# State-space, gated, pooled and feed-forward network over 256 tokens

A Trainium2 kernel in Tile, and a series of changes to it. Each change is traced through the code, then its result is given.

The kernel runs a state-space stage in `s5`, then `main` runs a gated unit, a convolutional feed-forward, a pooling stage, a second feed-forward and the output. The weights in `self.pieces` are streamed by DMA into `self.st` and split on ScalarE and VectorE into a high and a low part, held in `self.ring` except for the first low part, and TensorE forms each product with them from three matmuls into PSUM tiles, of tag "mm" except for the first gated tile. Each of the 16 output tiles is evacuated by the generator `sums`, which stores `ym[:, i]` and gathers the squares and cross terms of the tiles in `acc`, except those of the last one, which stay in `self.last_q`. `norms` totals these across partitions with `self.ones`, takes an inverse root by Newton steps and spreads it to `bc`, and `chain` or the final loop applies it to `ym` and `x`. The framework derives the semaphores between engines from the tile accesses, and the code's own order of generators in `fins` decides what is traced when.

## The inputs

The reference program's inputs, by name, type and shape:

~~~text
x: float32 [1, 256, 2048]
c: float32 [1, 2048]
ctx: float32 [1, 256, 2048]
c_ctx: float32 [2048]
ada_w: float32 [2, 2048, 12288]
ada_b: float32 [2, 12288]
norm_g: float32 [2, 4, 2048]
s5_lam_re: float32 [1, 2, 128, 64]
s5_lam_im: float32 [1, 2, 128, 64]
s5_log_step: float32 [1, 2, 128]
s5_b_re: float32 [1, 2, 128, 64, 16]
s5_b_im: float32 [1, 2, 128, 64, 16]
s5_c_re: float32 [1, 2, 128, 16, 64]
s5_c_im: float32 [1, 2, 128, 16, 64]
s5_d: float32 [1, 2048]
s5_glu_w: float32 [1, 2048, 4096]
pool_w: float32 [1, 4, 512, 512]
pool_scale: float32 [1, 2048]
ffn_up: float32 [2, 2048, 11264]
ffn_conv: float32 [2, 3, 11264]
ffn_conv_b: float32 [2, 11264]
ffn_down: float32 [2, 5632, 2048]
~~~

## The kernel

This version passes the check below. Parts that the changes do not touch are left out, as marked.

~~~python
import concourse.bass as bass
from concourse import mybir
F16 = mybir.dt.float16
F32 = mybir.dt.float32
I32 = mybir.dt.int32
AF = mybir.ActivationFunctionType
OP = mybir.AluOpType
PSUM = bass.MemoryType.PSUM
DRAM = bass.MemoryType.DRAM
P = 128
NT = 16
SEQ = 256
NG = 128
HG = 64
NFF = 44
WS = 128.0
EPS = 1e-6
MAGIC = 12582912.0
C_ID, C_BO, C_ON, C_MK, C_SEL, C_E = 0, 128, 256, 384, 400, 408
C_N = C_E + 1024
Q_AB, Q_NG, Q_CB, Q_PS, Q_D, Q_C = 0, 192, 320, 496, 512, 528
Q_N = Q_C + 32
ORDER = """
# ... lines 24 to 37 left out
class Net:
    def __init__(self, tc, A):
        self.tc, self.nc, self.A = tc, tc.nc, A
    def tt(self, out, a, b, op):
        self.nc.vector.tensor_tensor(out=out, in0=a, in1=b, op=op)
    def mul(self, out, a, b):
        self.tt(out, a, b, OP.mult)
    def add(self, out, a, b):
        self.tt(out, a, b, OP.add)
    def sub(self, out, a, b):
        self.tt(out, a, b, OP.subtract)
    def ts(self, out, a, s1, op0, s2=None, op1=None):
        if op1 is None:
            self.nc.vector.tensor_scalar(out, a, s1, None, op0)
        else:
            self.nc.vector.tensor_scalar(out, a, s1, s2, op0, op1)
    def stt(self, out, a, s, b, op0, op1):
        self.nc.vector.scalar_tensor_tensor(out, a, s, b, op0, op1)
    def act(self, out, a, f, scale=1.0, bias=0.0):
        if isinstance(bias, float) and bias == 0.0:
            self.nc.scalar.activation(out, a, f, scale=scale)
        else:
            self.nc.scalar.activation(out, a, f, bias=bias, scale=scale)
    def copy(self, out, a, scale=1.0):
        self.act(out, a, AF.Copy, scale)
    def mm(self, out, l, r, start, stop):
        self.nc.tensor.matmul(out, l, r, start=start, stop=stop)
    def rsqrt(self, y, a, t):
        yi = y.bitcast(I32)
        ti = t.bitcast(I32)
        self.ts(ti, a.bitcast(I32), 1, OP.logical_shift_right)
        self.ts(yi, ti, -1.0, OP.mult, 1597463007.0, OP.add)
        for _ in range(3):
            self.stt(t, y, -0.5, y, OP.mult, OP.mult)
            self.mul(t, t, a)
            self.stt(y, t, 1.5, y, OP.add, OP.mult)
# ... lines 74 to 171 left out
    PART = (
# ... lines 173 to 177 left out
    def units(self):
        for i, (m, c0, n) in enumerate(self.PART[:8]):
            kn = 2048 // n
            for k in range(0, NT, kn):
                yield i, k, kn
    def feed(self, n=1):
        for _ in range(n):
            if self.todo:
                self.feed1()
    def feed1(self):
# ... lines 188 to 197 left out
        if k0 == 0:
            self.gv = self.mst.tile([P, nq], F32, tag="sm", name=f"gv{part}")
# ... lines 200 to 210 left out
    def finish(self):
# ... lines 212 to 218 left out
        rows = self.small.tile([P, nq], F32, tag="rows", name=f"rows{i}")
        self.copy(rows, self.gv)
        pc = self.mst.tile([P, nb, 8], F32, tag="bc", name=f"gc{i}")
# ... lines 222 to 225 left out
        pv = self.small.tile([P, 2, 4, nb], F32, tag="pcs", name=f"pcs{i}")
# ... lines 227 to 249 left out
    def load(self):
        q = self.loaded
        if q < len(self.pieces):
            self.loaded += 1
            self.nc.sync.dma_start(self.st[q % 3][:, : self.pieces[q].shape[-1]], self.pieces[q])
    def parts(self, q):
        n = self.pieces[q].shape[-1]
        hi, lo = self.ring[q % 4]
        return self.st[q % 3][:, :n], hi[:, :n], (lo if q else self.low0)[:, :n]
    def high(self, p):
        while self.highs <= p and self.highs < len(self.pieces):
            w, hi, lo = self.parts(self.highs)
            self.highs += 1
            self.copy(hi, w, WS)
    def ensure(self, p):
        while self.lows <= p and self.lows < len(self.pieces):
            self.high(self.lows)
            w, hi, lo = self.parts(self.lows)
            self.lows += 1
            self.stt(lo, w, WS, hi, OP.mult, OP.subtract)
            self.load()
    def take(self):
        self.piece += 1
        return self.parts(self.piece - 1)[1:]
    def prods(self, ps, hi, lo, vh, vl, first, last):
        self.mm(ps, hi, vh, first, False)
        self.mm(ps, hi, vl, False, False)
        self.mm(ps, lo, vh, False, last)
    def half_pair(self, ps, k0):
        hi, lo = (t.rearrange("p (k v n) -> p k v n", k=8, v=2) for t in self.take())
        for v in range(2):
            for k in range(8):
                self.prods(ps[v], hi[:, k, v], lo[:, k, v], self.uh(k0 + k), self.ul(k0 + k), k0 + k == 0, k0 + k == NT - 1)
    def uh(self, k):
        return self.zh[k // 8][:, k % 8]
    def ul(self, k):
        return self.zl[k // 8][:, k % 8]
    def glu0(self):
        self.pg0 = [self.mst.tile([P, SEQ], F32, tag=tg, name=f"pg0_{tg}") for tg in ("sm", "bc")]
        self.half_pair(self.pg0, 0)
    def run(self):
# ... lines 291 to 295 left out
        with tc.tile_pool(name="const", bufs=1) as cp, tc.tile_pool(name="mst", bufs=1, space=PSUM) as self.mst, tc.manual_schedule():
            self.con = cp.tile([P, C_E], F32, name="con")
            self.par = cp.tile([P, Q_N], F32, name="par")
            self.cpad = cp.tile([P, NT, 32], F32, name="cpad")
            self.mod = cp.tile([P, 12, 2, NT], F32, name="mod")
            self.Z = cp.tile([P, 4096], F32, name="Z")
            self.st = [cp.tile([P, 2048], F32, name=f"st{i}") for i in range(4)]
            self.G = cp.tile([P, 12288], F32, name="G")
            self.XW = cp.tile([P, 8192], F32, name="XW")
            self.X, self.WL = self.XW[:, 0:4096], self.XW[:, 4096:8192]
            self.Y = cp.tile([P, 4160], F32, name="Y")
            self.WH = cp.tile([P, 4096], F32, name="WH")
# ... lines 308 to 313 left out
            sg = cp.tile([P, NT, 2], F32, name="sg")
# ... lines 315 to 322 left out
    def s5(self):
        tc, nc, A = self.tc, self.nc, self.A
        con, par = self.con, self.par
        with tc.tile_pool(name="s5c", bufs=1) as cp, tc.tile_pool(name="tb", bufs=2) as tb, tc.tile_pool(
            name="small", bufs=1
        ) as self.small, tc.tile_pool(name="s5y", bufs=1, space=PSUM) as pp, tc.tile_pool(name="s5tr", bufs=2, space=PSUM) as ptr:
# ... lines 329 to 331 left out
            Z = [self.Z[:, i * 2048 : (i + 1) * 2048] for i in range(2)]
            U = self.Y.rearrange("p (g k) -> p g k", k=64)
            Bb = self.WH[:, 0:3072].rearrange("p (v x) -> p v x", v=3)
            TA = self.WH[:, 3072:4032].rearrange("p (k v g) -> p k v g", k=5, v=3)
            QX = cp.tile([P, 3, 8, HG], F32, name="QX")
            QY = self.st[3][:, 0:1536].rearrange("p (v s g) -> p v s g", v=3, s=8)
            QO = cp.tile([P, 3, 8, HG], F32, name="QO")
            ab = cp.tile([P, 2, NG], F32, name="ab")
            fr = cp.tile([P, 3, NG], F32, name="fr")
            rst = cp.tile([P, 2, 32], F32, name="rst")
            ck = cp.tile([P, 4, HG], F32, name="ck")
            gsc = cp.tile([P, 4, 4], F32, name="gsc")
# ... lines 344 to 355 left out
            def pos_lo(x):
                v = x.rearrange("p g (r j) -> p (g r) j", j=8)
                self.add(v, v, pos[:, 0:256][:, :, None].to_broadcast([P, 256, 8]))
            def pos_hi(x, tab):
                v = x.rearrange("p g (r j) -> p g r j", j=8)
                self.add(v, v, tab.rearrange("p (g x) -> p g x", g=64)[:, :, None, :].to_broadcast([P, 64, 4, 8]))
            def stats(x, v):
                st = ptr.tile([P, 16, 32], F32, tag="tr", name=f"st{v}")
                for h in range(2):
                    sq = e[4 + h].rearrange("p (g k) -> p g k", k=32)
                    self.act(sq, x[:, h * 64 : (h + 1) * 64], AF.Square)
                    for k in range(4):
                        self.mm(st, con[:, C_BO : C_BO + 128], sq[:, k * 16 : (k + 1) * 16], h == 0 and k == 0, h == 1 and k == 3)
                return st
            def stats2(sts):
                a = self.small.tile([P, 2, 32], F32, name="ra")
                t = self.small.tile([P, 2, 32], F32, name="rt")
                for v in range(2):
                    nc.vector.tensor_reduce(a[:, v], sts[v].rearrange("p g k -> p k g"), mybir.AxisListType.X, OP.add)
                self.ts(a, a, EPS, OP.add)
                self.rsqrt(rst, a, t)
            def rbc(v):
                return rst[:, v][:, None, :].to_broadcast([P, 64, 32])
# ... lines 379 to 382 left out
            def disc1():
                yield from self.exp(dt, ls, w[:, 3], w[:, 4])
                self.mul(th, li, dt)
                self.mul(w[:, 7], lr, dt)
            def disc2():
                gens = [
                    self.sincos(ab[:, 1], ab[:, 0], th, w[:, 3], w[:, 4], w[:, 5], w[:, 6]),
                    self.exp(mg, w[:, 7], v3[:, 0], v3[:, 1]),
                ]
                while gens:
                    for g in list(gens):
                        if next(g, 0) == 0:
                            gens.remove(g)
                    yield 1
# ... lines 397 to 414 left out
            def bdiff(g0, g1):
                b = Bb[:, :, g0 * 16 : g1 * 16]
                self.sub(b[:, 0], b[:, 2], b[:, 1])
# ... lines 418 to 434 left out
            def powers(h, pw):
                t = tb.tile([P, 2, 4, HG], F32, tag="t", name=f"pt{h}")
# ... lines 437 to 453 left out
            def q_b(QB, pf):
                self.copy(QB[0:64], pf[0:64, :, ::-1])
                self.copy(QB[64:128], pf[64:128])
            def q_o(pw):
                self.copy(QO[0:64], pw[0:64, 1:4])
                self.copy(QO[64:128], pw[64:128, 1:4, ::-1])
            def q_a(pw):
                self.ts(TA[:, 0, 0:2], pw[:, 0:2, 7], 0.0, OP.add)
                t = self.small.tile([P, 2, HG], F32, name="qat", tag="sc1")
                for k in range(5):
                    if k < 4:
                        re, im = TA[:, k, 0], TA[:, k, 1]
                        self.mul(t[:, 0], re, re)
                        self.mul(t[:, 1], im, im)
                        self.stt(TA[:, k + 1, 1], re, 2.0, im, OP.mult, OP.mult)
                        self.sub(TA[:, k + 1, 0], t[:, 0], t[:, 1])
                    self.ts(TA[:, k, 2], TA[:, k, 1], -1.0, OP.mult)
            def gsc4(q, r, l):
                return q[:, r, :, l : l + 8].rearrange("p s g -> p g s")[:, :, :, None].to_broadcast([P, 8, 8, 16])
            def c_load(h, b):
                t = self.small.tile([P, 2, 8, 16], F32, name=f"cb{h}_{b}", tag="cb", bufs=3)
                nc.gpsimd.dma_start(t, A["c"][h * 8 + b])
                self.cb[h, b] = t
# ... lines 477 to 479 left out
            def b_ops(h, b, QB, Bk, Bt):
# ... lines 481 to 483 left out
                Cz = self.small.tile([P, 4, 2, 2, 32], F32, name=f"Cz{h}_{b}", tag="Cz", bufs=2)
# ... lines 485 to 500 left out
            def b_turn(h, b):
                bk, bt, Cz = self.bp.pop((h, b))
                for r in range(2):
                    ps = ptr.tile([P, 8, 128], F32, tag="tr", name=f"pb{h}_{b}_{r}")
# ... lines 505 to 508 left out
                lg = ptr.tile([P, 2, 512], F32, tag="tr", name=f"lg{h}_{b}")
# ... lines 510 to 521 left out
                L = lag[b]
                self.copy(L[:, 7:15].rearrange("p s c -> p (s c)"), lg[:, 1, 0:128])
                self.copy(L[:, 0:7].rearrange("p s c -> p (s c)"), lg[:, 0, 0:112])
                dm = self.small.tile([P, 2, 16], F32, name=f"dm{h}_{b}", tag="dm", bufs=2)
# ... lines 526 to 530 left out
            def s_unit(h, b, Bt):
                bt = Bt.rearrange("p (g r x) -> p g r x", g=8, r=2)
                ps = ptr.tile([P, 8, 2, 64], F32, tag="tr", name=f"pS{h}_{b}")
# ... lines 534 to 541 left out
            def tree(ga, gb):
                n, st = 16, 2
                ng = gb - ga
                for lev in range(5):
# ... lines 546 to 548 left out
                    A_ = TA[:, lev, 0, ga:gb][:, None, None, :].to_broadcast([P, n, 2, ng])
                    B_ = TA[:, lev, 1:3, ga:gb][:, None].to_broadcast([P, n, 2, ng])
                    t = [tb.tile([P, n, 2, ng], F32, tag="t", name=f"tr{self.nst}_{i}") for i in range(2)]
# ... lines 552 to 561 left out
            def scan():
                A_ = TA[:, 0, 0][:, None, :].to_broadcast([P, 2, HG])
                for k in range(31):
                    H = Sl[:, k]
                    t1 = self.small.tile([P, 2, HG], F32, name=f"sc1_{self.nst}", tag="sc1")
                    t2 = self.small.tile([P, 2, HG], F32, name=f"sc2_{self.nst}", tag="sc2")
                    self.nst += 1
                    self.mul(t1, A_, H)
                    self.mul(t2, TA[:, 0, 1:3], H[:, ::-1])
                    self.add(t1, t1, Sl[:, k + 1])
                    self.add(Sl[:, k + 1], t1, t2)
                    yield 1
            def o_view(b):
                k = b % 3
                return self.G[:, k * 3072 : (k + 1) * 3072].rearrange("p (v g s c) -> p v g s c", v=3, g=8, s=8)
            Mm = [self.X[:, i * 1024 : (i + 1) * 1024] for i in range(4)] + [e[4][:, 1024:2048]]
            Hm = [QX.rearrange("p v s g -> p (v s g)")[:, i * 768 : (i + 1) * 768].rearrange("p (g v k) -> p g v k", g=8, v=3) for i in range(2)]
            def c_ops(h, b):
                cb = self.cb.pop((h, b))
                cd = self.small.tile([P, 8, 16], F32, name=f"cd{h}_{b}", tag="cd", bufs=2)
                O = o_view(b)
                l = b * 8
                def k(r):
                    c = cd if r == 0 else cb[:, r - 1]
                    self.mul(O[:, r], c[:, :, None, :].to_broadcast([P, 8, 8, 16]), gsc4(QO, r, l))
# ... lines 587 to 592 left out
            def m_turn(h, b):
                L = lag[b].rearrange("p s c -> p (s c)")
                ps = ptr.tile([P, 8, 128], F32, tag="tr", name=f"pm{h}_{b}")
                for t in range(8):
                    nc.tensor.transpose(ps[:, t], L[:, (7 - t) * 16 : (7 - t) * 16 + 128], self.ident)
                self.copy(Mm[b % 5].rearrange("p (g t c) -> p t g c", g=8, t=8), ps.rearrange("p t (g c) -> p t g c", g=8))
            def hist(b):
                Hs = Hm[b % 2]
                l = b * 8
                self.copy(Hs[0:64, :, 1:3], Sl[0:64, :, :, l : l + 8].rearrange("p k r g -> p g r k"))
                self.copy(Hs[64:128, :, 1:3], Sl[64:128, ::-1, :, l : l + 8].rearrange("p k r g -> p g r k"))
                nc.gpsimd.tensor_tensor(out=Hs[:, :, 0], in0=Hs[:, :, 1], in1=Hs[:, :, 2], op=OP.add)
            def y_unit(h, b):
                if b % 4 == 0:
                    self.yt[h, b // 4] = pp.tile([P, 1024], F32, tag="y", name=f"y{h}_{b}")
# ... lines 608 to 620 left out
            def y_out(J):
                z = tb.tile([P, 8, 8, 16], F32, tag="t", name=f"gz{J}")
                self.act(z, self.yt[J // 2, J % 2].rearrange("p (g s c) -> p s g c", g=8, s=8), AF.Gelu_apprx_tanh)
                yield 1
                ps = ptr.tile([P, 8, 4, 32], F32, tag="tr", name=f"pz{J}")
# ... lines 626 to 632 left out
            def columns(J, es):
                c = slice(4 * J, 4 * J + 4)
                for v in range(2):
                    self.stt(gsc[:, 2 * v], self.mod[:, 1, v, c], 1.0, par[:, Q_NG + 4 * J : Q_NG + 4 * J + 4], OP.add, OP.mult)
                    self.ts(gsc[:, 2 * v + 1], self.mod[:, 0, v, c], 0.0, OP.add)
                pk = ptr.tile([P, 8, 4, 4], F32, tag="tr", name=f"pk{J}")
                for g in range(8):
                    self.mm(pk[:, g], es[:, g], gsc, True, True)
                j = 32 * (J % 2)
                self.copy(ck[:, :, j : j + 32].rearrange("p v (g q) -> p v g q", g=8), pk.rearrange("p g v q -> p v g q"))
            def mod_of(h, g0, g1, v):
                t = slice(32 * (1 - v), 32 * (1 - v) + 32)
                out = U[:, g0:g1, t]
                return out, rx[:, g0:g1] if h and v == 0 else out
            def modulate(h, j, v):
                s = slice(32 * j, 32 * j + 32)
                out, src = mod_of(h, 32 * j, 32 * j + 32, v)
                c = lambda i: ck[:, 2 * v + i, s][:, :, None].to_broadcast([P, 32, 32])
                mid = src if h else out
                self.mul(mid, src, c(0))
                yield 1
                self.add(out, mid, c(1))
            def scaled(b0, b1):
                s = slice(b0 * 8, b1 * 8)
                self.mul(U[:, s, 32:64], xr[:, s], rst[:, 1][:, None, :].to_broadcast([P, (b1 - b0) * 8, 32]))
                yield 1
                self.mul(U[:, s, 0:32], cx[:, s], rst[:, 0][:, None, :].to_broadcast([P, (b1 - b0) * 8, 32]))
# ... lines 660 to 662 left out
            def inputs():
                self.mul(U[:, 0:HG, 0:32], rc, rbc(0))
                yield 1
                pos_hi(rx, tab)
                yield 1
                self.mul(rx, rx, rbc(1))
            def es_load():
                es[1] = tb.tile([P, 8, 128], F32, tag="t", name="es1")
                nc.gpsimd.dma_start(es[1], A["con"][:, C_E:].rearrange("p (g x) -> p g x", g=8))
            self.yt = {}
            pw = [pview(e[3]), pview(Z[1])]
            pf = [QO, QX]
            QB = [QX, QY]
# ... lines 676 to 678 left out
            def st(v):
                sts[v] = stats((cx, xr)[v], v)
            ops = {
# ... lines 682 to 687 left out
                "lB": lambda: nc.sync.dma_start(Bb[:, 1:3], A["b"][1]),
                "lc": lambda: nc.gpsimd.dma_start(rc, A["cck"][:, HG:, :]),
                "lx": lambda: nc.gpsimd.dma_start(rx, A["xck"][:, HG:, :]),
                "lt": lambda: nc.gpsimd.dma_start(tab, A["pck"][:, 256:]),
                "le": es_load,
                "sc": lambda: st(0),
# ... lines 694 to 734 left out
            steps = (s.split("*") for s in ORDER.split())
            for tok in (s[0] for s in steps for _ in range(int(s[1]) if len(s) > 1 else 1)):
                if tok in live:
                    if next(live[tok], 0) == 0:
# ... lines 739 to 741 left out
                if hasattr(r, "__next__"):
                    live[tok] = r
                    next(r)
            assert not any(next(r, 0) for r in live.values())
            self.feed(-self.unit % 16)
            self.finish()
    def main(self):
        tc, nc, A = self.tc, self.nc, self.A
        par, con = self.par, self.con
        with tc.tile_pool(name="m1", bufs=1) as mp, tc.tile_pool(name="tm", bufs=2) as tm, tc.tile_pool(
            name="mps", bufs=6, space=PSUM
        ) as mps:
            mst = self.mst
            x = self.X.rearrange("p (k t) -> p k t", t=SEQ)
            ym = self.Y[:, 0:4096].rearrange("p (k t) -> p k t", t=SEQ)
            ghi, glo = (self.G[:, i * 5632 : (i + 1) * 5632].bitcast(F16).rearrange("p (k t) -> p k t", t=SEQ) for i in range(2))
            acc = self.G[:, 11264:12288].rearrange("p (v t) -> p v t", v=4)
            gac = mp.tile([P, 1024], F32, name="gac")
            ring_a = [self.st[3], mp.tile([P, 2048], F32, name="ra")]
            vec = mp.tile([P, 3, NT], F32, name="vec")
            cvs = mp.tile([P, 2, 3, 88], F32, name="cvs")
            pcm = self.G[:, 11264 : 11264 + 8 * 4 + 8 * 64]
            load, high, ensure, take, prods, uh, ul = self.load, self.high, self.ensure, self.take, self.prods, self.uh, self.ul
            uf = self.Z.rearrange("p (k t) -> p k t", t=SEQ)
            cvf = cvs.rearrange("p l w t -> p (l w t)")
            nc.gpsimd.dma_start(pcm, A["pcm"])
            nc.gpsimd.dma_start(cvf, A["cv"])
            nc.gpsimd.dma_start(x, A["xcm"])
            def position():
                self.add(
                    x[:, 0:8].rearrange("p i (r c) -> p (i r) c", c=64),
                    x[:, 0:8].rearrange("p i (r c) -> p (i r) c", c=64),
                    pcm[:, 0:32][:, :, None].to_broadcast([P, 32, 64]),
                )
                self.add(
                    x[:, 8:16].rearrange("p i (r c) -> p i r c", c=64),
                    x[:, 8:16].rearrange("p i (r c) -> p i r c", c=64),
                    pcm[:, 32:].rearrange("p (i c) -> p i c", i=8)[:, :, None, :].to_broadcast([P, 8, 4, 64]),
                )
                self.ts(cvf, cvf, 1.0 / WS, OP.mult)
            def gate(l, n, m, s):
                q = Q_NG + (l * 4 + n) * 16
                self.stt(vec[:, 0], self.mod[:, l * 6 + m, 0], s, par[:, q : q + 16], OP.mult, OP.mult)
            def scale(l, n, m):
                q = Q_NG + (l * 4 + n) * 16
                self.stt(vec[:, 1], self.mod[:, l * 6 + m, 0], 1.0, par[:, q : q + 16], OP.add, OP.mult)
            late = []
            self.hold = False
            pick = mp.tile([P, 2, 32], F32, name="pick")
            nc.gpsimd.memset(pick, 0.0)
            for r in range(2):
                nc.gpsimd.memset(pick[:, r, r : r + 1], 1.0)
            def gemv_out(m, q):
                yield 1
                self.hold = False
                if q == 0:
                    self.gr = mst.tile([P, 272], F32, tag="sm", name=f"gm{m}")
                gr = self.gr
                for j in range(4):
                    self.mm(gr[32 * j : 32 * j + 32, 0:256], pick[:, q], gac[:, j * 256 : j * 256 + 256], q == 0, q == 1)
                if q == 0:
                    return
                yield 1
                rows = tm.tile([P, 256], F32, tag="sg", name=f"gr{m}")
                self.copy(rows, gr[:, 0:256])
                yield 1
                for b in range(2):
                    self.mm(gr[:, 256 + 8 * b : 264 + 8 * b], rows[:, b * 128 : b * 128 + 128], con[:, C_SEL : C_SEL + 8], True, True)
                yield 1
                ps = gr[:, 256:272].rearrange("p (b r q) -> p r q b", b=2, r=2)
# ... lines 812 to 814 left out
            def gemv():
                base = self.unit
                todo = [(m, q, k) for m in range(self.have + 1, 12) for q in range(2) for k in range(0, NT, 2)]
                def load(u):
                    if u < len(todo):
                        nc.sync.dma_start(ring_a[u % 2], A["ada"][base + u])
# ... lines 821 to 823 left out
                for u, (m, q, k0) in enumerate(todo):
                    w = ring_a[u % 2].rearrange("p (k n) -> p k n", k=2)
                    for k in range(2):
                        c = self.cpad[:, k0 + k, 0:1]
                        if k0 + k == 0:
                            self.ts(gac, w[:, k], c, OP.mult)
                        else:
                            self.stt(gac, w[:, k], c, gac, OP.mult, OP.add)
                        if k0 + k == NT - 1:
                            late.append(gemv_out(m, q))
                            self.hold = True
                        if k == 1:
                            load(u + 2)
                        yield
                self.rate = 0.0
                while True:
                    yield
            self.have = self.unit // 16 - 1
            self.credit = 0.0
            adv = gemv()
            def gemv_late():
                if late and next(late[0], 0) == 0:
                    late.clear()
            def need(m):
                while self.have < m:
                    if late:
                        gemv_late()
                    else:
                        next(adv)
            def some():
                self.credit += self.rate
                gemv_late()
                while self.credit >= 1.0 and not self.hold:
                    self.credit -= 1.0
                    next(adv)
            fins = []
            def step():
                for g in list(fins):
                    if next(g, 0) == 0:
                        fins.remove(g)
            def after(more=True):
                some()
                if more:
                    ensure(self.piece + 3)
                step()
            def drain():
                while fins:
                    step()
            def pair(ps, fin, last=False):
                for k0 in (0, 8):
                    self.half_pair(ps, k0)
                    if k0:
                        fins.append(fin)
                    after(not (last and k0))
            msx = mp.tile([P, 2], F32, name="msx")
            def sums(n, i, ps, sq, s, lag=False):
                self.nq += 1
                q = acc if i == 0 else tm.tile([P, 4, SEQ], F32, tag="q", name=f"q{self.nq}", bufs=3)
                self.act(ym[:, i], ps, AF.Copy, s)
                self.act(q[:, 0], ps, AF.Square, sq)
                if n > 1:
                    self.act(q[:, 2], ym[:, i], AF.Square)
                if n == 4:
                    self.act(q[:, 3], x[:, i], AF.Square)
                yield 1
                if n > 1:
                    self.stt(q[:, 1], ym[:, i], 2.0, x[:, i], OP.mult, OP.mult)
                if i == NT - 1:
                    self.last_q = q
                elif i:
                    if lag:
                        yield 1
                    self.add(acc[:, 0:n], acc[:, 0:n], q[:, 0:n])
            self.nq = 0
            def rsqrt2(y, a, t):
                self.ts(t.bitcast(I32), a.bitcast(I32), 1, OP.logical_shift_right)
                self.ts(y.bitcast(I32), t.bitcast(I32), -1.0, OP.mult, 1597463007.0, OP.add)
                c = lambda v, i: v[:, i : i + 1]
                for k in (3.0, 12.0, 768.0):
                    for i in range(2):
                        self.ts(c(t, i), c(y, i), c(a, i), OP.mult, c(y, i), OP.mult)
                    for i in range(2):
                        self.stt(c(y, i), c(t, i), -k, c(y, i), OP.add, OP.mult)
            def norms(n, meanwhile=None):
                self.nq += 1
                def total(t, nm):
                    ps = mps.tile([P, 4, 2], F32, tag="mm", name=f"{nm}{self.nq}")
                    for v in range(n):
                        for hf in range(2):
                            self.mm(ps[:, v, hf : hf + 1], t[:, v, hf * 128 : hf * 128 + 128], self.ones[:, 0:1], True, True)
                    return ps[:, 0:n]
                sm = tm.tile([P, 4, 2], F32, tag="sa", name=f"sa{self.nq}")
                r = tm.tile([P, 2], F32, tag="r", name=f"r{self.nq}")
                w = tm.tile([P, 2, 2], F32, tag="rw", name=f"rw{self.nq}")
                t = tm.tile([P, 2, 2], F32, tag="rt", name=f"rt{self.nq}")
                bc = [pl.tile([P, SEQ], F32, tag=tg, name=f"{tg}{self.nq}bc") for pl, tg in ((mst, "bc"), (mps, "mm"))]
                dg = tm.tile([P, 2, 2, 128], F32, tag="hc", name=f"dg{self.nq}")
                for g in fins[:-1]:
                    for _ in g:
                        pass
                pa = total(acc, "pa")
                drain()
                self.ts(sm[:, 0:n], pa, 0.0, OP.add)
                self.ts(sm[:, 0], sm[:, 0], EPS, OP.add)
                if n == 4:
                    self.ts(sm[:, 3], sm[:, 3], EPS, OP.add)
                self.add(sm[:, 0:n], sm[:, 0:n], total(self.last_q, "pq"))
                if meanwhile:
                    meanwhile()
                if n == 4:
                    self.ts(msx, sm[:, 3], 0.0, OP.add)
                def spread(v):
                    for hf in range(2):
                        self.ts(dg[:, v, hf], self.ident, w[:, v, hf : hf + 1], OP.mult, -0.25, OP.mult)
                    for hf in range(2):
                        self.mm(bc[v][:, hf * 128 : hf * 128 + 128], self.ones, dg[:, v, hf], True, True)
                c = lambda v, i: v[:, i : i + 1]
                rsqrt2(w[:, 0], sm[:, 0], t[:, 0])
                spread(0)
                if n == 1:
                    return bc
                self.ts(r, w[:, 0], -1.0 / 8192.0, OP.mult)
                for i in range(2):
                    self.ts(c(t[:, 0], i), c(sm[:, 2], i), c(r, i), OP.mult, c(sm[:, 1], i), OP.add)
                for i in range(2):
                    self.ts(c(msx, i), c(t[:, 0], i), c(r, i), OP.mult, c(msx, i), OP.add)
                rsqrt2(w[:, 1], msx, t[:, 1])
                spread(1)
                return bc
            def chain(bc, sh, parted=True):
                parts = [(0, 1), (1, 2)] + [(i, i + 2) for i in range(2, NT, 2)]
                tl = {}
                def op_t(a, b):
                    self.mul(ym[:, a:b], ym[:, a:b], bc[0][:, None, :].to_broadcast([P, b - a, SEQ]))
                def op_x(a, b):
                    self.add(x[:, a:b], x[:, a:b], ym[:, a:b])
                def op_r(a, b):
                    t = uf[:, a:b]
                    if parted:
                        t = tl[a] = tm.tile([P, 2, SEQ], F32, tag="u", name=f"u{self.nq}_{a}", bufs=3)
                    self.mul(t[:, : b - a], x[:, a:b], bc[1][:, None, :].to_broadcast([P, b - a, SEQ]))
                    for i in range(a, b):
                        self.act(t[:, i - a], t[:, i - a], AF.Identity, vec[:, 1, i : i + 1], sh[:, i : i + 1])
                    if parted:
                        self.copy(self.zh[a // 8][:, a % 8 : a % 8 + b - a], t[:, : b - a])
                def op_lo(a, b):
                    if not parted:
                        return
                    s = slice(a % 8, a % 8 + b - a)
                    self.sub(self.zl[a // 8][:, s], tl.pop(a)[:, : b - a], self.zh[a // 8][:, s])
                op_t(*parts[0])
                for s, ab in enumerate(parts):
                    op_x(*ab)
                    if s + 1 < len(parts):
                        op_t(*parts[s + 1])
                    op_r(*ab)
                    if s:
                        op_lo(*parts[s - 1])
                        yield parts[s - 1][1]
                op_lo(*parts[-1])
                yield NT
            def glu_fin(i, ps):
                sg = tm.tile([P, SEQ], F32, tag="sg", name=f"sg{i}")
                self.act(sg, ps[1], AF.Sigmoid, 1.0 / WS)
                self.stt(sg, ps[0], 1.0 / WS, sg, OP.mult, OP.mult)
                yield 1
                yield from sums(4, i, sg, 1.0, vec[:, 0, i : i + 1])
            def glu_job(i):
                ps = [mps.tile([P, SEQ], F32, tag="mm", name=f"pg{i}_{v}") for v in range(2)]
                pair(ps, glu_fin(i, ps), i == NT - 1)
            def up_fin(l, i, pv):
                h = tm.tile([P, 2, SEQ], F32, tag="hc", name=f"hc{l}_{i}")
                c = lambda v: v * NFF + i
                cv = lambda k, v: cvs[:, l, k, c(v) : c(v) + 1]
                for v in range(2):
                    self.act(h[:, v], pv[v], AF.Identity, cv(1, v), par[:, Q_CB + l * 88 + c(v) : Q_CB + l * 88 + c(v) + 1])
                for v in range(2):
                    self.stt(h[:, v, 1:SEQ], pv[v][:, 0 : SEQ - 1], cv(0, v), h[:, v, 1:SEQ], OP.mult, OP.add)
                for v in range(2):
                    self.stt(h[:, v, 0 : SEQ - 1], pv[v][:, 1:SEQ], cv(2, v), h[:, v, 0 : SEQ - 1], OP.mult, OP.add)
                yield 1
                self.act(h[:, 1], h[:, 1], AF.Silu)
                self.mul(h[:, 0], h[:, 0], h[:, 1])
                yield 1
                self.copy(ghi[:, i], h[:, 0])
                self.sub(glo[:, i], h[:, 0], ghi[:, i])
            def up_first(l, bc, sh):
                p0 = self.piece
                self.piece += 4
                ensure(p0 + 1)
                pv = [mps.tile([P, SEQ], F32, tag="mm", name=f"pf{l}_{v}") for v in range(4)]
                k = 0
                for done in chain(bc, sh):
                    while k < done:
                        if k % 8 == 0:
                            ws = [[t.rearrange("p (k n) -> p k n", k=8) for t in self.parts(p0 + k // 4 + i)[1:]] for i in range(2)]
                        for i in range(2):
                            hi, lo = ws[i]
                            for v in range(2):
                                w = slice(v * 128, v * 128 + 128)
                                prods(pv[2 * i + v], hi[:, k % 8, w], lo[:, k % 8, w], uh(k), ul(k), k == 0, k == NT - 1)
                        k += 1
                        if k == 2:
                            ensure(p0 + 2)
                            high(p0 + 3)
                        if k == 6:
                            ensure(p0 + 3)
                ensure(p0 + 5)
                for i in range(2):
                    fins.append(up_fin(l, i, pv[2 * i : 2 * i + 2]))
                after()
            def up_job(l, i):
                ps = [mps.tile([P, SEQ], F32, tag="mm", name=f"pu{l}_{i}_{v}") for v in range(2)]
                pair(ps, up_fin(l, i, ps))
            def down_job(l, j):
                ps = mps.tile([P, SEQ], F32, tag="mm", name=f"pd{l}_{j}")
                for f0 in (0, 16, 32):
# ... lines 1041 to 1044 left out
                    if f0 == 32:
                        if j == 0:
                            need(l * 6 + 5)
                            gate(l, 3, 5, 1.0 / WS)
                        fins.append(sums(3 - 2 * l, j, ps, 1.0 / WS, vec[:, 0, j : j + 1]))
                        if j == NT - 1:
                            break
                    after()
            def ffn(l, bc, rates):
                self.rate = rates[0]
                up_first(l, bc, self.mod[:, l * 6 + 3, 0])
                for i in range(2, NFF):
                    up_job(l, i)
                self.rate = rates[1]
                for j in range(NT):
                    if j == NT - 1:
                        self.rate = 0.0
                    down_job(l, j)
# ... lines 1063 to 1065 left out
            vts = [mem[i][:, j : j + 1024].rearrange("p (h n) -> p h n", h=2) for i in (4, 0) for j in (0, 1024)]
            def pool_load():
                nc.sync.dma_start(mem[0], A["pool"][0])
                nc.sync.dma_start(mem[1], A["pool"][1])
                nc.sync.dma_start(mem[3], A["band"])
                nc.sync.dma_start(mem[2], A["pool"][2])
            def pooling(bc):
                need(8)
                self.mul(vec[:, 2], self.mod[:, 8, 0], par[:, Q_NG + 80 : Q_NG + 96])
                self.mul(vec[:, 2], vec[:, 2], par[:, Q_PS : Q_PS + 16])
                out = chain(bc, self.mod[:, 6, 0], False)
                done = 0
                def ahead(n):
                    nonlocal done
                    while done < min(n, NT):
                        done = next(out)
                def first(g):
                    ahead(4 * g + 4)
                    pv = [mps.tile([P, 512], F32, tag="mm", name=f"pp{g}_{h}") for h in range(2)]
                    for k in range(4):
                        for h in range(2):
                            self.mm(pv[h], uf[:, 4 * g + k, h * 128 : h * 128 + 128], wp[g][:, k], k == 0, k == 3)
                    if g == 1:
                        nc.sync.dma_start(mem[1], A["pool"][3])
                    ahead(8 if g == 0 else NT)
                    if g:
                        some()
                        some()
                    if g == 1:
                        ensure(self.piece + 3)
                    for h in range(2):
                        self.copy(vts[g][:, h], pv[h])
                def second(g):
                    vt = vts[g]
                    for o in range(4):
                        ps = mps.tile([P, SEQ], F32, tag="mm", name=f"py{g}_{o}")
                        for h, a, first, last in ((0, 120, True, False), (1, 120, False, True), (0, 0, True, True)):
                            t = slice(a, 256 if a else 120)
                            self.mm(ps[:, t], vt[:, h, o * 128 : o * 128 + 128], band[:, h, g, t], first, last)
                        i = g * 4 + o
                        fins.append(sums(3, i, ps, par[:, Q_PS + i : Q_PS + i + 1], vec[:, 2, i : i + 1], True))
                        if i < NT - 1:
                            step()
                first(0)
                first(1)
                second(0)
                first(2)
                second(1)
                second(2)
                first(3)
                second(3)
# ... lines 1117 to 1122 left out
            self.rate = 1.45
            for i in range(NT):
                if i == NT - 2:
                    self.rate = 0.0
                if i:
                    glu_job(i)
                else:
                    self.half_pair(self.pg0, 8)
                    fins.append(glu_fin(0, self.pg0))
                    after()
            need(4)
            scale(0, 2, 4)
            bc = norms(4)
            ffn(0, bc, (1.4, 1.5))
            pool_load()
            need(7)
            scale(1, 0, 1)
            bc = norms(3)
            self.rate = 0.5
            pooling(bc)
            self.rate = 0.0
            need(10)
            scale(1, 2, 4)
            bc = norms(3)
            ffn(1, bc, (0.5, 0.5))
            out = [None] * NT
            def ahead_of(i):
                ps = mps.tile([P, 512], F32, tag="mm", name=f"xo{i}")
                self.mm(ps, self.ident, x[:, i : i + 2], True, False)
                return ps
            def xs():
                for i in (0, 4, 8):
                    out[i] = ahead_of(i)
            bc = norms(1, xs)
            out[12] = ahead_of(12)
            for i in range(0, NT, 2):
                self.mul(ym[:, i : i + 2], ym[:, i : i + 2], bc[0][:, None, :].to_broadcast([P, 2, SEQ]))
                if out[i] is None:
                    self.add(x[:, i : i + 2], x[:, i : i + 2], ym[:, i : i + 2])
                else:
                    self.mm(out[i], self.ident, ym[:, i : i + 2], False, True)
                    self.copy(x[:, i : i + 2], out[i].rearrange("p (v t) -> p v t", v=2))
                nc.sync.dma_start(A["out"][:, i : i + 2], x[:, i : i + 2])
def prep(inputs):
    import numpy as np
    f = {k: np.asarray(v) for k, v in inputs.items()}
    D = {}
    col = lambda a: np.moveaxis(a.reshape(a.shape[:-1] + (-1, 128)), -1, 0)
    gam = np.arange(128).reshape(4, 4, 8).transpose(0, 2, 1).reshape(128)
    def ck(a):
        return a.reshape(32, 8, 128, 16)[:, :, gam].transpose(1, 3, 2, 0).reshape(128, 128, 32)
    x = f["x"][0]
    D["xck"] = ck(x)
# ... lines 1176 to 1179 left out
    def enc(n):
        a = np.arange(n, dtype=np.float32)[:, None] * om[None]
        return np.concatenate([np.sin(a), np.cos(a)], -1).astype(np.float32)
    er, ec = enc(4), enc(64)
    r_ck = np.broadcast_to(er.T.reshape(64, 16, 4)[gam[:64]].transpose(1, 0, 2)[None], (8, 16, 64, 4)).reshape(128, 256)
# ... lines 1185 to 1239 left out
    D["pool"] = f["pool_w"][0].reshape(4, 4, 128, 512).transpose(0, 2, 1, 3).reshape(4, 128, 2048)
    return {k: np.ascontiguousarray(v, np.float32) for k, v in D.items()}
def kernel(**inputs):
    import numpy as np
    import concourse.bacc as bacc
    import concourse.tile as tile
    from concourse.bass_utils import run_bass_kernel_spmd
    nc = bacc.Bacc("TRN2", target_bir_lowering=False, num_devices=1)
    arrays = prep(inputs)
    A = {k: nc.dram_tensor(k, v.shape, mybir.dt.from_np(v.dtype), kind="ExternalInput").ap() for k, v in arrays.items()}
    A["out"] = nc.dram_tensor("out_0_dram", (128, 16, 256), F32, kind="ExternalOutput").ap()
# ... lines 1251 to 1253 left out
    o = r.results[0]["out_0_dram"]
    return np.ascontiguousarray(o.transpose(2, 1, 0)).reshape(1, 256, 2048)
~~~

## The check

Each version is built for the chip and then run in the instruction-level simulator with its race detector on. The run must end, and the outputs must be finite and agree with the reference within bounds. A version can fail by a data race (a PSUM bank conflict among them), a semaphore race, a deadlock, NaN or inf, wrong values, a read of memory that it has not written, or a refusal by the build. The simulator fills memory that was never written with NaN and refuses most reads of bytes that still belong to an earlier tile. Tile gives a tile its slot at its first write; tiles of one tag take their slots in the order in which the code first writes them, while other ready work may be reordered; a deadlock over slots is found when the kernel is built.

## Change 1, to the kernel above

~~~diff
--- before.py
+++ after.py
@@ -782,6 +782,8 @@
             def gate(l, n, m, s):
                 q = Q_NG + (l * 4 + n) * 16
                 self.stt(vec[:, 0], self.mod[:, l * 6 + m, 0], s, par[:, q : q + 16], OP.mult, OP.mult)
+                self.stt(self.two[:, 1:2], vec[:, 0, 15:16], 1.0 / s**2, vec[:, 0, 15:16], OP.mult, OP.mult)
+                self.mul(self.two[:, 1:2], self.two[:, 1:2], self.ones[:, 0:1])
             def scale(l, n, m):
                 q = Q_NG + (l * 4 + n) * 16
                 self.stt(vec[:, 1], self.mod[:, l * 6 + m, 0], 1.0, par[:, q : q + 16], OP.add, OP.mult)
@@ -876,15 +878,25 @@
                         fins.append(fin)
                     after(not (last and k0))
             msx = mp.tile([P, 2], F32, name="msx")
+            self.two = mp.tile([P, 2], F32, name="two")
+            self.copy(self.two[:, 0:1], self.ones[:, 0:1])
             def sums(n, i, ps, sq, s, lag=False):
                 self.nq += 1
                 q = acc if i == 0 else tm.tile([P, 4, SEQ], F32, tag="q", name=f"q{self.nq}", bufs=3)
+                end = i == NT - 1
+                if end:
+                    self.act(q[:, 0], ps, AF.Square, sq)
                 self.act(ym[:, i], ps, AF.Copy, s)
-                self.act(q[:, 0], ps, AF.Square, sq)
-                if n > 1:
-                    self.act(q[:, 2], ym[:, i], AF.Square)
-                if n == 4:
-                    self.act(q[:, 3], x[:, i], AF.Square)
+                if not end:
+                    self.act(q[:, 0], ps, AF.Square, sq)
+                    if n > 1:
+                        self.act(q[:, 2], ym[:, i], AF.Square)
+                    if n == 4:
+                        self.act(q[:, 3], x[:, i], AF.Square)
+                if n == 4 and i == 0:
+                    e = tm.tile([P, 4, SEQ], F32, tag="q", name="qx", bufs=3)
+                    self.act(e[:, 3], x[:, NT - 1], AF.Square)
+                    self.add(acc[:, 3], acc[:, 3], e[:, 3])
                 yield 1
                 if n > 1:
                     self.stt(q[:, 1], ym[:, i], 2.0, x[:, i], OP.mult, OP.mult)
@@ -906,12 +918,9 @@
                         self.stt(c(y, i), c(t, i), -k, c(y, i), OP.add, OP.mult)
             def norms(n, meanwhile=None):
                 self.nq += 1
-                def total(t, nm):
-                    ps = mps.tile([P, 4, 2], F32, tag="mm", name=f"{nm}{self.nq}")
-                    for v in range(n):
-                        for hf in range(2):
-                            self.mm(ps[:, v, hf : hf + 1], t[:, v, hf * 128 : hf * 128 + 128], self.ones[:, 0:1], True, True)
-                    return ps[:, 0:n]
+                def total(ps, t, v):
+                    for hf in range(2):
+                        self.mm(ps[:, v, hf : hf + 1], t[:, v, hf * 128 : hf * 128 + 128], self.ones[:, 0:1], True, True)
                 sm = tm.tile([P, 4, 2], F32, tag="sa", name=f"sa{self.nq}")
                 r = tm.tile([P, 2], F32, tag="r", name=f"r{self.nq}")
                 w = tm.tile([P, 2, 2], F32, tag="rw", name=f"rw{self.nq}")
@@ -921,17 +930,22 @@
                 for g in fins[:-1]:
                     for _ in g:
                         pass
-                pa = total(acc, "pa")
+                p0, pq, pa = [mps.tile([P, 4, 2], F32, tag="mm", name=f"{nm}{self.nq}") for nm in ("p0", "pq", "pa")]
+                total(p0, acc, 0)
                 drain()
-                self.ts(sm[:, 0:n], pa, 0.0, OP.add)
-                self.ts(sm[:, 0], sm[:, 0], EPS, OP.add)
-                if n == 4:
-                    self.ts(sm[:, 3], sm[:, 3], EPS, OP.add)
-                self.add(sm[:, 0:n], sm[:, 0:n], total(self.last_q, "pq"))
+                q = self.last_q
+                for hf in range(2):
+                    self.mm(pq[:, hf], q[:, 0, hf * 128 : hf * 128 + 128], self.two, True, True)
+                for v in range(1, n):
+                    total(pa, acc, v)
+                if n > 1:
+                    for hf in range(2):
+                        self.mm(pq[:, 2, hf : hf + 1], q[:, 1, hf * 128 : hf * 128 + 128], self.ones[:, 0:1], True, True)
+                by = lambda i: pq[:, 0:2, i]
+                self.ts(sm[:, 0], p0[:, 0], EPS, OP.add)
+                self.add(sm[:, 0], sm[:, 0], by(0))
                 if meanwhile:
                     meanwhile()
-                if n == 4:
-                    self.ts(msx, sm[:, 3], 0.0, OP.add)
                 def spread(v):
                     for hf in range(2):
                         self.ts(dg[:, v, hf], self.ident, w[:, v, hf : hf + 1], OP.mult, -0.25, OP.mult)
@@ -942,6 +956,11 @@
                 spread(0)
                 if n == 1:
                     return bc
+                self.ts(sm[:, 1:n], pa[:, 1:n], 0.0, OP.add)
+                if n == 4:
+                    self.ts(msx, sm[:, 3], EPS, OP.add)
+                self.add(sm[:, 2], sm[:, 2], by(1))
+                self.add(sm[:, 1], sm[:, 1], pq[:, 2])
                 self.ts(r, w[:, 0], -1.0 / 8192.0, OP.mult)
                 for i in range(2):
                     self.ts(c(t[:, 0], i), c(sm[:, 2], i), c(r, i), OP.mult, c(sm[:, 1], i), OP.add)
@@ -1072,6 +1091,8 @@
             def pooling(bc):
                 need(8)
                 self.mul(vec[:, 2], self.mod[:, 8, 0], par[:, Q_NG + 80 : Q_NG + 96])
+                self.mul(self.two[:, 1:2], vec[:, 2, 15:16], vec[:, 2, 15:16])
+                self.mul(self.two[:, 1:2], self.two[:, 1:2], self.ones[:, 0:1])
                 self.mul(vec[:, 2], vec[:, 2], par[:, Q_PS : Q_PS + 16])
                 out = chain(bc, self.mod[:, 6, 0], False)
                 done = 0
~~~

The change takes the last tile's squared-output sum from a matmul of its `q[:, 0]` against `self.two`, moves its `x` square to the first tile, and splits the totals in `norms`. Two things are to be checked: whether `self.two[:, 1:2]` holds the last tile's squared gain over `sq`, times `self.ones`, at each `norms`, and whether every plane of `p0`, `pq` and `pa` read is written first.

`gate` writes `vec[:, 0]` as `self.mod` times `s` times the `par` slice, squares entry 15 with the factor `1.0 / s**2`, and multiplies by `self.ones[:, 0:1]`. In `down_job` both `s` and the `sq` of `sums` are `1.0 / WS`, so the column times `q[:, 0]` is the square of `ym`. In `glu_fin`, `sg` already carries `1.0 / WS` and `sq` is 1.0; the `gate` call of that stage is not printed, and the column is right there with `s` equal to 1.0, the value that leaves the passing kernel's `ym` unscaled against the root of `q[:, 0]`. `pooling` squares `vec[:, 2, 15:16]` before the `Q_PS` factor enters, and its `sq` is that factor. Each rewrite is traced after the preceding `norms`, so column 1 is the right weight.

`p0` is written and read only at plane 0. `pq[:, hf]` takes two columns for each half, which fills planes 0 and 1 for `by(0)` and `by(1)`. `pq[:, 2]` and `pa[:, 1:n]` are written when `n > 1` and read only after `if n == 1:` has returned. The last tile writes `q[:, 0]` and `q[:, 1]`, the two planes read, and `acc[:, 3]` receives its `x` square through `e`. Every plane read is written.

Verdict: it passes the check.

Result: the version passed the check.

## Change 2, on top of change 1

~~~diff
--- before.py
+++ after.py
@@ -879,7 +879,7 @@
                     after(not (last and k0))
             msx = mp.tile([P, 2], F32, name="msx")
             self.two = mp.tile([P, 2], F32, name="two")
-            self.copy(self.two[:, 0:1], self.ones[:, 0:1])
+            nc.gpsimd.memset(self.two, 1.0)
             def sums(n, i, ps, sq, s, lag=False):
                 self.nq += 1
                 q = acc if i == 0 else tm.tile([P, 4, SEQ], F32, tag="q", name=f"q{self.nq}", bufs=3)
~~~

The change fills both columns of `self.two` with a GpSimd memset of 1.0 in place of a ScalarE copy of `self.ones[:, 0:1]` into column 0. Two things are to be checked: whether column 0 of `self.two` carries the same weight that `self.ones[:, 0:1]` gives `p0`, and whether column 1 is rewritten by `gate` or `pooling` after the memset and before each `norms` that uses it.

`total(p0, acc, 0)` weighs tiles 0 to 14 by `self.ones[:, 0:1]`, and `by(0)` weighs the last tile by column 0 of `self.two`. The constants 3.0, 12.0 and 768.0 make `rsqrt2` return -8192 times the inverse root, and `-0.25` in `spread` turns this into 2048 times it. The definition of `self.ones` is not printed, but the matmul with it must give the plain inverse root in `bc`, so an entry of `self.ones` is 1/2048, one over 16 tiles of 128 features. The memset stores 1.0 in column 0, so the last tile weighs 2048 times as much as each other tile.

Column 1 is rewritten in full by both new lines of `gate` and by those of `pooling`, each already multiplied by `self.ones[:, 0:1]`, so the memset's value there is replaced. No printed line writes column 0 again.

With equal tiles `sm[:, 0]` becomes 15/16 + 128 times the mean square, about 129 in place of 1. `bc[0]` shrinks by about 11 in every `norms`, and the scaled `ym` added to `x` is wrong.

Verdict: it gives wrong values.

Result: the version gave wrong values.

~~~text
output 0 (1, 256, 2048): relative error 4.209e-01 (under 2e-2 is asked for); farthest at (0, 255, 1849): 2.1187968254089355 for -2.068997621536255
~~~

## Change 3, on top of change 1

~~~diff
--- before.py
+++ after.py
@@ -939,8 +939,7 @@
                 for v in range(1, n):
                     total(pa, acc, v)
                 if n > 1:
-                    for hf in range(2):
-                        self.mm(pq[:, 2, hf : hf + 1], q[:, 1, hf * 128 : hf * 128 + 128], self.ones[:, 0:1], True, True)
+                    total(pq, q, 2)
                 by = lambda i: pq[:, 0:2, i]
                 self.ts(sm[:, 0], p0[:, 0], EPS, OP.add)
                 self.add(sm[:, 0], sm[:, 0], by(0))
~~~

The change replaces the two explicit matmuls into `pq[:, 2]` with a call to `total(pq, q, 2)`. Two things are to be checked: whether the plane of `self.last_q` that this call reads is written for the last tile and holds the cross term that `sm[:, 1]` needs, and whether the call's writes leave `pq[:, 0:2]` intact for `by(0)` and `by(1)`.

For `i == NT - 1`, `sums` writes `q[:, 0]` before its `yield 1` and the cross term `q[:, 1]` after it. The activations into `q[:, 2]` and `q[:, 3]` stand under `if not end:`. `total` uses one index for both sides: it writes `ps[:, v, hf : hf + 1]` and reads `t[:, v, hf * 128 : hf * 128 + 128]`. With `v` equal to 2 it reads `q[:, 2]`, which the last tile never wrote, and not the cross term in plane 1.

Tag "q" has `bufs=3`. In the gated stage `e` and the tiles of `i` 1 to 15 make 16 tiles in three slots, so the last tile's slot held an earlier one, whose bytes still lie in plane 2.

On the output side the call writes columns 4 and 5 of `pq`, while `by(0)` and `by(1)` read columns 0 to 3, so those stay intact. The fault is met in `norms(4)`, at the first matmul of this call, as a read of an earlier tile's bytes. A chip would sum a stale square into `sm[:, 1]`.

Verdict: it reads memory that it has not written, or goes out of bounds.

Result: the version read memory that it had not written, or went out of bounds.

~~~text
RuntimeError: Attempt to read data for sbuf tensor q17_6032 (id: 326) accessed memory that's potentially conflicting with
  - q13_5727 (line 885, 
~~~

## Change 4, to the kernel above

~~~diff
--- before.py
+++ after.py
@@ -928,8 +928,6 @@
                 if n == 4:
                     self.ts(sm[:, 3], sm[:, 3], EPS, OP.add)
                 self.add(sm[:, 0:n], sm[:, 0:n], total(self.last_q, "pq"))
-                if meanwhile:
-                    meanwhile()
                 if n == 4:
                     self.ts(msx, sm[:, 3], 0.0, OP.add)
                 def spread(v):
~~~

The change removes the call of `meanwhile` from `norms`, so `xs` is still passed in but never run. Two things are to be checked: whether the final loop forms the right `x[:, i : i + 2]` when `out[0]`, `out[4]` and `out[8]` stay None, and whether `out[12]` still gets an "mm" slot and keeps its partial sum until its second matmul.

`out` starts as `[None] * NT`, and `xs`, the only writer of entries 0, 4 and 8, is no longer called. The loop tests `if out[i] is None:` and for those pairs takes `self.add(x[:, i : i + 2], x[:, i : i + 2], ym[:, i : i + 2])`, after the `self.mul` has scaled `ym`. No matmul has changed `x`, so the add forms the same sum as the PSUM path, and the DMA that follows waits on that tracked write.

`out[12]` is made after `norms` returns. Its tile of 512 fp32 values fills one 2 KiB bank. The totals "pa" and "pq" and the last `down_job` tiles are read by instructions traced earlier, and `bc[1]` is never written, so one of the six slots frees without waiting on the loop. The first matmul uses start True, the second start False on the same 512 columns. The PSUM page of the Trainium skill says that a matmul without the first flag adds where the bit is set. No other tile shares the bank between them, so `x[:, 12:14]` plus the scaled `ym` results.

Verdict: it passes the check.

Result: the version passed the check.
